# A change to a kernel

A Trainium2 kernel in Tile. Each change is traced through the code before it is run; then its result is given, and at the end why.

## The inputs

From the reference program:

~~~python
D_MODEL = 1024
BATCH = 1
SEQ = 512
DEPTH = 2
DEC_BATCH = 8
DEC_SEQ = 1
PAST_LEN = 2048
PAGE_SIZE = 128
N_A_LAYERS = DEPTH // 2
N_B_LAYERS = DEPTH - N_A_LAYERS
POOL_WINDOWS = (2, 4, 8, 16)
N_POOL_GROUPS = len(POOL_WINDOWS)
POOL_GROUP = D_MODEL // N_POOL_GROUPS
POOL_BUF = max(POOL_WINDOWS) - 1
N_HEADS = 16
N_KV = 4
HPG = N_HEADS // N_KV
HEAD_DIM = D_MODEL // N_HEADS
ROT_DIM = HEAD_DIM // 4
ROPE_THETA = 500000.0
L_CMP = 32
STRIDE = 16
CMP_PARTS = L_CMP // STRIDE
CMP_HIDDEN = 2 * HEAD_DIM
L_SEL = 64
SEL_RATIO = L_SEL // STRIDE
N_SEL = 16
WINDOW = 512
N_BRANCH = 3
D_FF = 4 * D_MODEL
NSA_QBLOCK = 32
RMS_EPS = 1e-6
NEG_INF = -1e30
FORCE_SCORE = 1e9
kernel_name = 'yoco_pool_nsa_step'
_drawn_inputs = setup_inputs
def setup_inputs(seed: int = 0) -> dict:
    key = jax.random.key(seed)
    ks = jax.random.split(key, 24)
    f32 = jnp.float32
    n_pages = PAST_LEN // PAGE_SIZE
    n_used = DEC_BATCH * n_pages
    n_pool = n_used + max(1, n_used // 4)
    win_buf = min(WINDOW, PAST_LEN)
    def nrm(k, shape, s=1.0):
        return jax.random.normal(k, shape, f32) * s
    page_table = jax.random.permutation(ks[6], n_pool)[:n_used].reshape(DEC_BATCH, n_pages).astype(jnp.int32)
    return {
        'x_prompt': nrm(ks[0], (BATCH, SEQ, D_MODEL)),
        'x_sample': nrm(ks[1], (DEC_BATCH, DEC_SEQ, D_MODEL)),
        'state_pool': nrm(ks[2], (N_A_LAYERS, DEC_BATCH, POOL_BUF, D_MODEL)),
        'cache_cmp_kv': nrm(ks[3], (n_pool, PAGE_SIZE, 2, N_KV, HEAD_DIM)),
        'cache_sel_kv': nrm(ks[4], (n_pool, PAGE_SIZE, 2, N_KV, HEAD_DIM)),
        'state_win_kv': nrm(ks[5], (DEC_BATCH, win_buf, 2, N_KV, HEAD_DIM)),
        'page_table': page_table,
        'norm_mix': 1.0 + nrm(ks[7], (DEPTH, D_MODEL), 0.05),
        'norm_ffn': 1.0 + nrm(ks[8], (DEPTH, D_MODEL), 0.05),
        'pool_w': nrm(ks[9], (N_A_LAYERS, N_POOL_GROUPS, POOL_GROUP, POOL_GROUP), POOL_GROUP ** -0.5),
        'pool_scale': 1.0 + nrm(ks[10], (N_A_LAYERS, D_MODEL), 0.1),
        'w_qg': nrm(ks[11], (N_B_LAYERS, D_MODEL, N_HEADS * HEAD_DIM + N_HEADS * N_BRANCH), D_MODEL ** -0.5),
        'w_o': nrm(ks[12], (N_B_LAYERS, N_HEADS * HEAD_DIM, D_MODEL), (N_HEADS * HEAD_DIM) ** -0.5),
        'norm_kv': 1.0 + nrm(ks[13], (D_MODEL,), 0.05),
        'w_kv': nrm(ks[14], (D_MODEL, N_BRANCH * 2 * N_KV * HEAD_DIM), D_MODEL ** -0.5),
        'cmp_pe': nrm(ks[15], (L_CMP, 2, HEAD_DIM), 0.1),
        'cmp_w1': nrm(ks[16], (2, L_CMP, HEAD_DIM, CMP_HIDDEN), (L_CMP * HEAD_DIM) ** -0.5),
        'cmp_w2': nrm(ks[17], (2, CMP_HIDDEN, HEAD_DIM), CMP_HIDDEN ** -0.5),
        'mlp_up': nrm(ks[18], (DEPTH, D_MODEL, D_FF), D_MODEL ** -0.5),
        'mlp_down': nrm(ks[19], (DEPTH, D_FF, D_MODEL), D_FF ** -0.5),
        'norm_final': 1.0 + nrm(ks[20], (D_MODEL,), 0.05),
    }
def setup_inputs(seed=0):
    import zlib
    import numpy as np
    out = dict(_drawn_inputs(seed))
    spreads = {}
    factors = {'cache_sel_kv': 3.282, 'cmp_pe': 3.359}
    for name, (base, spread) in spreads.items():
        noise = np.random.default_rng([zlib.crc32(name.encode()), seed]).standard_normal(out[name].shape)
        drawn = base * np.exp(spread * noise) if base else spread * noise
        out[name] = __import__('jax').numpy.asarray(drawn.astype(out[name].dtype))
    for name, factor in factors.items():
        out[name] = (out[name] * factor).astype(out[name].dtype)
    return out
~~~

## The kernel

This version passes the check below. Parts that the changes do not touch are left out, as marked.

~~~python
import concourse.bass as bass
import concourse.tile as tile
from concourse import mybir
from concourse.bass import ds
F32 = mybir.dt.float32
F32R = mybir.dt.float32r
BF16 = mybir.dt.bfloat16
I32 = mybir.dt.int32
AF = mybir.ActivationFunctionType
OP = mybir.AluOpType
AX = mybir.AxisListType
PSUM = bass.MemoryType.PSUM
P = 128
T = 512
DB = 8
NT = T + DB
NH = NT // 2
CT = 8
NPAGE = 16
# ... lines 20 to 23 left out
PERIOD, LATE, FIRST, SPREAD = 21.92, 87.71, 0, 0.90
BIAS = {"s0": 126.8, "s1": 1530.0, "s2": 706.1, "max0": 625.0, "max1": 112.7, "max2": -147.8, "exp0": 1016.1,
# ... lines 26 to 29 left out
        "v1EF": 190.6, "v1AB": -23.7, "v0AB": -663.7, "oh": -100.4, "ot": 429.9, "hi": 803.5, "lo": 144.1,
        "key": 1513.1, "top": 1424.0, "val": 3.2, "wt": -28.0, "soft": 213.6}
# ... lines 32 to 34 left out
KV_ORDER = (0, 1, 3, 2, 4, 5, 6, 7, 8, 9, 10, 13, 11, 12, 14, 15, 17, 19, 16, 20, 18)
# ... lines 36 to 43 left out
class Op:
    def __init__(self, eng, cost, run, after=(), bufs=(), due=1e9, lag=0.2, bias=0.0):
        self.bias = bias
        self.eng, self.cost, self.run, self.due, self.lag = eng, cost, run, due, lag
        self.after, self.bufs, self.end = [o for o in after if o], bufs, None
        for b in bufs:
            b.users.append(self)
def emit(ops, rings, taken=()):
    for o in reversed(ops):
        for p in o.after:
            p.due = min(p.due, o.due - o.cost - p.lag)
# ... lines 55 to 60 left out
    for q in queue.values():
        q.sort(key=lambda o: o.due - o.cost + o.bias)
    free = {e: 0.0 for e in queue}
    now = 0.0
    def start(o):
        t = now
        for p in o.after:
            if p.end is None:
# ... lines 69 to 71 left out
        for b in o.bufs:
            old = turns[b.kind]
            if b in old:
                continue
            x = len(old) + want.get(b.kind, 0) - rings[b.kind]
            want[b.kind] = want.get(b.kind, 0) + 1
            if x >= 0:
                for u in old[x].users:
                    if u.end is None:
# ... lines 81 to 83 left out
    while any(queue.values()):
        soon = []
        for e, q in queue.items():
# ... lines 87 to 90 left out
            for o in q:
                t = start(o)
                if t is None:
# ... lines 94 to 109 left out
class Job:
    after = None
    def __init__(self, pe=None, post=None, prep=None, loads=(), hook=None, free_prep=None, free_pe=None, bar=False):
        self.pe, self.post, self.prep, self.loads, self.hook, self.bar = pe, post, prep, loads, hook, bar
        self.free_prep, self.free_pe = free_prep or {}, free_pe or {}
def trunk(tc, a, o):
    nc = tc.nc
    a_in = a
    V, S, G, TE = nc.vector, nc.scalar, nc.gpsimd, nc.tensor
    pools = {}
    def pool(key, bufs=1, **kw):
        cm = tc.tile_pool(name=key, bufs=bufs, reuse_waits="tile", **kw)
        pools[key] = (cm, cm.__enter__())
        return pools[key][1]
    def close(*keys):
        for key in keys:
            pools.pop(key)[0].__exit__(None, None, None)
# ... lines 127 to 129 left out
    wp = pool("wp")
# ... lines 131 to 135 left out
    sums = [hd.tile([P, 16, 128], F32, name=f"sums{i}") for i in range(12)]
# ... lines 137 to 142 left out
    w2 = con.tile([P, 2, 2, 64], F32, name="w2")
# ... lines 144 to 155 left out
    def lo_of(out, x, hi):
        V.tensor_tensor(out, x, hi.bitcast(F32), op=OP.subtract)
    class W:
        def __init__(self, src, kt=8, m=128, hi=None, lo=None, home=lambda: (wp, 2)):
            self.src, self.kt, self.m, self.hi, self.lo, self.home = src, kt, m, hi, lo, home
        def load(self):
            self.raw = wp.tile([P, 8, 128], F32, name="wraw", bufs=3)
            nc.sync.dma_start(self.raw[:, 0:self.kt, 0:self.m], self.src)
        def parts(self):
            return [x[:, 0:self.kt, 0:self.m] for x in (self.raw, self.hi, self.lo)]
        def high(self):
            if self.hi is None:
                p, n = self.home()
                self.hi = p.tile([P, 8, 128], F32R, name="whi", bufs=n)
                self.lo = p.tile([P, 8, 128], F32R, name="wlo", bufs=n)
            raw, hi, _ = self.parts()
            S.activation(hi, raw, AF.Copy)
        def low(self):
            raw, hi, lo = self.parts()
            lo_of(lo, raw, hi)
        def split(self):
            self.high()
            self.low()
    def gemm(ps, w, xs, koff=0, m=128, cols=(0, 1)):
        n = len(xs)
        for k, (xh, xl) in enumerate(xs):
            for wt, x in ((w.hi, xh), (w.hi, xl), (w.lo, xh)):
                for i in cols:
                    TE.matmul(ps[0:m, i, 0:NH], wt[:, koff + k, 0:m], x[:, i * NH:(i + 1) * NH],
                              start=(k == 0 and wt is w.hi and x is xh), stop=(k == n - 1 and wt is w.lo))
    jobs = []
    room = {"w": 2, "craw": 4, "kvs": 0, "w2": 0}
    def run(js, ahead=1, done=0):
        n = len(js)
        queue = {k: [(i, f) for i, j in enumerate(js) for c, f in j.loads if c == k] for k in room}
        issued = {k: 0 for k in room}
        def pump():
            for k in room:
                q = queue[k]
                while issued[k] < len(q) and room[k] > 0:
                    q[issued[k]][1]()
                    issued[k] += 1
                    room[k] -= 1
        with_prep = [i for i, j in enumerate(js) if j.prep]
        bars = [i for i, j in enumerate(js) if j.bar]
        def preps(i):
# ... lines 202 to 209 stand in the diff
                done += 1
                for c, m in js[k].free_prep.items():
                    room[c] += m
                pump()
        late = {}
        pump()
        preps(-1)
        for i in range(n + 8):
            for f in late.pop(i, ()):
                f()
            if i >= n:
                continue
            j = js[i]
            if j.hook:
                for d in sorted(late):
                    for f in late.pop(d):
                        f()
                j.hook()
            pump()
            if j.pe:
                j.pe()
            if j.after:
                j.after()
            if j.post:
                for d, f in enumerate(j.post if isinstance(j.post, list) else [j.post]):
                    if f:
                        late.setdefault(i + 1 + d, []).insert(0, f)
            for k, m in j.free_pe.items():
                room[k] += m
            pump()
            preps(i)
    def view(ps):
        return ps[:, :, 0:NH]
    def tmp(name="tmp"):
        return st["tmp"].tile([P, NT], F32, name="tmp", bufs=2)
    st = {}
    def sq_acc(ct, rows=None):
# ... lines 247 to 249 left out
        q = tmp()
        S.activation(q, h[:, ct], AF.Square)
        V.tensor_add(accn, accn, q)
    def inv_rms(ps):
        S.preload_act_table_set(SETS)
        for i in range(2):
            sl = slice(i * NH, (i + 1) * NH)
            S.activation(rn[:, sl], ps[i][:, 0:NH], AF.Ln, bias=eps[:, 0:1])
            S.activation(rn[:, sl], rn[:, sl], AF.Exp, scale=-0.5)
    def norm_job(emit=lambda: None):
        box = {}
        def pe():
            for i in range(2):
                box[i] = st["aux"]()
                TE.matmul(box[i][:, 0:NH], onesm, accn[:, i * NH:(i + 1) * NH], start=True, stop=True)
# ... lines 265 to 267 left out
        return Job(pe=pe, post=post)
    def scaled(gi, ct):
        S.activation(xn[:, ct, 0], h[:, ct], AF.Copy, scale=gv[:, gi, ct:ct + 1])
        V.scalar_tensor_tensor(xn[:, ct, 1], h[:, ct], gv[:, gi, ct:ct + 1], xn[:, ct, 0].bitcast(F32), op0=OP.mult, op1=OP.subtract)
# ... lines 272 to 279 left out
    st["tmp"] = pa
# ... lines 281 to 291 left out
    def pe_bias(e):
        box = {}
        def pe():
            box["ps"] = pp.tile([P, 512], F32, name="aux", bufs=2)
            for p in range(2):
                for r in range(8):
                    TE.matmul(box["ps"][:, 0:1], w1u[e, p].raw[:, r], pe_sb[:, e, p, r:r + 1],
# ... lines 299 to 301 left out
        if e == 1:
            return Job(pe=pe, post=post, loads=[("craw", load_w1v)])
        return Job(pe=pe, post=post, loads=[("w", w1u[e, p].load) for p in range(2)], free_pe={"w": 2})
    def split_w1(e):
        for p in range(2):
            u = w1u[e, p]
            u.hi, u.lo = w1hi[:, 8 * p:8 * p + 8], w1lo[:, 8 * p:8 * p + 8]
            u.split()
        if e == 1:
            d = w1u[e, 0]
            V.tensor_tensor(d.raw, d.raw, w1u[e, 1].raw, op=OP.subtract)
            d.hi, d.lo = (pools["pf"][1].tile([P, 8, 128], F32R, name=f"wd{x}") for x in range(2))
            d.split()
# ... lines 315 to 318 left out
    def first_loads():
# ... lines 320 to 324 left out
        nc.sync.dma_start(w2, a["w2"])
        room["w"] += 1
    count = {"craw": 0, "chi": 0}
    def cmp_job(b, e, rq):
        box = cmpbox.setdefault((b, e), {})
        part = {}
        def load(c):
            p, bufs = (pools["pu"][1], 1) if e == 0 and b % 2 and c else (pa, 3)
            r = box["raw", c] = p.tile([P, 8, 8, 32], F32, name="craw", bufs=bufs)
            for i, pg in enumerate(pages(b * NPAGE + c * 8, 8)):
# ... lines 335 to 337 left out
        def prep():
            p = pools["pu"][1] if e == 0 and rq % 2 else pa
            hi = p.tile([P, 2, NPAGE, 32], F32R, name="chi", bufs=1)
            lo = p.tile([P, 2, NPAGE, 32], F32R, name="clo", bufs=1)
            for c in range(2):
                src = box["raw", c][:, :, 2 * rq:2 * rq + 2]
                hv = hi.rearrange("p r i s -> p i r s")[:, 8 * c:8 * c + 8]
                lv = lo.rearrange("p r i s -> p i r s")[:, 8 * c:8 * c + 8]
                S.activation(hv, src, AF.Copy)
                lo_of(lv, src, hv)
            part["hi"] = hi.rearrange("p r i s -> p r (i s)")
            part["lo"] = lo.rearrange("p r i s -> p r (i s)")
        def pe():
            if rq == 0:
                box["ps"] = pp.tile([P, 512], F32, name="hid", bufs=2)
            for r in range(2):
                for p in range(2):
                    wk = 8 * p + 2 * rq + r
                    for wt, x in ((w1hi, part["hi"]), (w1hi, part["lo"]), (w1lo, part["hi"])):
                        TE.matmul(box["ps"][:, 0:508], wt[:, wk], x[:, r, 4 * p:4 * p + 508],
                                  start=(rq == 0 and r == 0 and p == 0 and wt is w1hi and x is part["hi"]),
                                  stop=(rq == 3 and r == 1 and p == 1 and wt is w1lo))
# ... lines 360 to 364 left out
        def prep_pairs():
# ... lines 366 to 368 left out
            d = tmp()[:, 0:512].rearrange("p (r i s) -> p i r s", r=2, i=NPAGE)
            y = [pools["pf"][1].tile([P, 2, NPAGE, 16], F32R, name=n) for n in ("dhi", "dlo")]
            for c in range(2):
# ... lines 372 to 376 left out
                V.tensor_tensor(d[:, i], src[:, :, 0:4:2], src[:, :, 1:4:2], op=OP.subtract)
# ... lines 378 to 380 left out
            part["x"] = [t.rearrange("p r z i s -> p r z (i s)") for t in x]
            part["d"] = [t.rearrange("p r i s -> p r (i s)") for t in y]
        def pe_pairs():
            if rq == 0:
                box["ps"] = [pp.tile([P, 512], F32, name="hid", bufs=2) for _ in range(2)]
            (xh, xl), (dh, dl) = part["x"], part["d"]
            wd = w1u[1, 0]
            for r in range(2):
                k = 2 * rq + r
                for n, (out, wh, wl, h_, l_) in enumerate((
                        (box["ps"][0][:, 0:256], w1hi[:, k], w1lo[:, k], xh[:, r, 1], xl[:, r, 1]),
                        (box["ps"][0][:, 256:512], w1hi[:, 8 + k], w1lo[:, 8 + k], xh[:, r, 0], xl[:, r, 0]),
                        (box["ps"][1][:, 0:256], wd.hi[:, k], wd.lo[:, k], dh[:, r], dl[:, r]))):
                    for m, (wt, x) in enumerate(((wh, h_), (wh, l_), (wl, h_))):
                        TE.matmul(out, wt, x, start=(k == 0 and m == 0 and n != 1), stop=(k == 7 and m == 2),
                                  skip_group_check=True)
        def sum_pairs():
            o1, o2, m = box["ps"][0][:, 0:256], box["ps"][0][:, 256:512], box["ps"][1][:, 0:256]
            t, u = tmp(), tmp()
# ... lines 400 to 409 left out
        loads = [] if rq else [("craw", lambda: load(0)), ("craw", lambda: load(1))]
# ... lines 411 to 413 left out
        if e == 1:
            return Job(pe=pe_pairs, post=[sum_pairs, gelu_pairs] if rq == 3 else None, prep=prep_pairs, loads=loads, free_prep=frees)
        return Job(pe=pe, post=post, prep=prep, loads=loads, free_prep=frees)
    cmpbox = {}
    def cmp_finish(b, e):
        box = cmpbox[b, e]
        def pe():
            ps = pp.tile([P, 512], F32, name="aux", bufs=2)
            box["ps2"] = ps.rearrange("p (g n) -> p g n", g=4)
            for gh in range(2):
                TE.matmul(box["ps2"][64 * gh:64 * gh + 64, 0:2, 0:127], w2[:, e, 0], box["h"][:, 2 * gh:2 * gh + 2, 0:127],
                          start=True, stop=True, skip_group_check=True)
# ... lines 426 to 432 left out
        out = [Job(pe=pe, post=post)]
        if e == 1:
            def pe2():
                box["ps3"] = pp.tile([P, 512], F32, name="aux", bufs=2)
                for gl in range(2):
                    TE.transpose(box["ps3"][0:127, gl * 128:gl * 128 + 128], box["t"][:, gl, 0:127], ident)
            def post2():
                V.tensor_copy(cV[0:127, b, :], box["ps3"][0:127, 0:256])
            out.append(Job(pe=pe2, post=post2))
# ... lines 442 to 453 left out
    def take(n):
        out = []
        while n and fill:
            j = fill.pop(0)
            if isinstance(j, list):
# ... lines 459 to 465 left out
    up = pu.tile([P, CT, 16], F32, name="up")
    first_sq = []
    def first_norm():
        box = {}
        def pe():
            box["ps"] = [pp.tile([P, 512], F32, name="aux", bufs=2) for i in range(2)]
            for ct in range(CT):
                for i in range(2):
                    TE.matmul(box["ps"][i][:, 0:NH], onesm, first_sq[ct // 2][:, ct % 2, i * NH:(i + 1) * NH],
                              start=(ct == 0), stop=(ct == CT - 1))
        return Job(pe=pe, post=lambda: inv_rms(box["ps"]))
    def pool_steps(gi):
        w = 2 << gi
        c = slice(2 * gi, 2 * gi + 2)
        box = {}
        def rows(x):
            if x == 0:
                box["u"] = pu.tile([P, 2, 16 + NT], F32, name="u", bufs=2)
                V.memset(box["u"][:, :, 0:16], 0.0)
                box["s"], box["first"] = box["u"], 0
            V.scalar_tensor_tensor(box["u"][:, x, 16:], h[:, 2 * gi + x], gv[:, 0, 2 * gi + x:2 * gi + x + 1], rn, op0=OP.mult, op1=OP.mult)
        def level(lev):
            if lev == 0:
                G.tensor_copy(up[:, c], box["u"][:, :, T:T + 16])
                G.tensor_copy(us[:, c, :, 15], box["u"][:, :, 16 + T:])
                if gi == 3:
                    G.dma_start(o["pool_p"], up)
                    G.dma_start(o["pool_s"], us)
            d, s, first = 1 << lev, box["s"], box["first"]
            n = pu.tile([P, 2, 16 + T], F32, name="ws", bufs=2)
            V.tensor_add(n[:, :, first + d:], s[:, :, first + d:16 + T], s[:, :, first:16 + T - d])
            box["s"], box["first"] = n, first + d
        def means():
# ... lines 499 to 501 left out
            V.scalar_tensor_tensor(d[:, :, 0:T], s[:, :, 16:], 1.0 / w, u[:, :, 16:16 + T], op0=OP.mult, op1=OP.subtract)
            r = pu.tile([P, 2, DB], F32, name="wr", bufs=1)
            V.tensor_reduce(r, us[:, c, :, 16 - w:], axis=AX.X, op=OP.add)
            V.scalar_tensor_tensor(d[:, :, T:], r, 1.0 / w, u[:, :, 16 + T:], op0=OP.mult, op1=OP.subtract)
        return ([lambda: rows(0), lambda: rows(1)] + [lambda lev=lev: level(lev) for lev in range(gi + 1)]
                + [means, lambda: (S.activation(xn[:, c, 0], box["d"], AF.Copy), lo_of(xn[:, c, 1], box["d"], xn[:, c, 0]))])
    def mm_tile():
        return st["mm"].tile([P, 2, 512], F32, name="mm", bufs=2)
    st["mm"] = pmm
    def gemm_job(w, xs, post, koff=0, m=128, load=True, kind="w"):
        box = {}
        def pe():
            box["ps"] = mm_tile()
            gemm(box["ps"], w, xs() if callable(xs) else xs, koff, m)
        extra = dict(loads=[(kind, w.load)], prep=w.split, free_prep={kind: 1}) if load else {}
        posts = post if isinstance(post, list) else [post]
        return Job(pe=pe, post=[f and (lambda f=f: f(box["ps"])) for f in posts], **extra)
    pool_w = [W(a["pw"][i]) for i in range(2)]
    def pool_post(ct):
        def post(ps):
            V.scalar_tensor_tensor(halves(h[:, ct]), view(ps), gv[:, 6, ct:ct + 1], halves(h[:, ct]), op0=OP.mult, op1=OP.add)
        return post
    def pool_unit(ct):
        gi = ct // 2
        xs = (lambda: [(xn[:, 2 * gi + k, 0], xn[:, 2 * gi + k, 1]) for k in range(2)])
        j = gemm_job(pool_w[ct // 4], xs, pool_post(ct), koff=2 * (ct % 4), load=(ct % 4 == 0))
# ... lines 528 to 539 left out
    jobs[-1].prep = lambda: split_w1(0)
    units = iter([pool_unit(ct) for ct in range(CT)])
    steps = iter([lambda: squares((0, 1)), lambda: squares((2, 3))] + [f for gi in range(4) for f in pool_steps(gi)])
    for c in LAYER:
# ... lines 544 to 547 left out
        elif c == "u":
            jobs.append(next(units))
        else:
            p, f = jobs[-1].post, next(steps)
            if isinstance(p, list):
# ... lines 553 to 555 left out
    def open_f():
        consts()
        close("pu")
        pool("pf")
    def mlp_jobs(l, filler, done, before=lambda: None):
        ap, kind = {}, "w2" if l else "w"
# ... lines 562 to 565 left out
        at = {}
        def up_post(f):
            def post(ps):
                r = tmp()
# ... lines 570 to 576 left out
        def down_post(q, ct):
            def post(ps):
                V.tensor_add(halves(h[:, ct]), halves(h[:, ct]), view(ps))
                if q == 3:
                    done(ct)
            return post
        js, units = [], []
        for q in range(4):
            if l and q:
                js += [j for i in range(4) for j in seven_jobs(q, i, at, ap)]
            for f in range(8 if not (l and q) else 0):
                js.append(gemm_job(W(a["up"][l, 8 * q + f]), xpairs, up_post(8 * q + f), kind=kind))
                if not l and q in (1, 2):
                    js[-1].after = lambda x=("wink", "winv")[q - 1], b=f: S.dma_start(o[x][b], a_in[x][b])
                if q == f == 0:
                    js[-1].post.insert(0, None)
                    js[-1].after = lambda: (before(), open_a())
                    units.append(js[-1])
                    js.append(norm_job())
                else:
                    units.append(js[-1])
                if l and 1 <= f <= 4:
                    units[-1].post[0] = lambda x=units[-1].post[0], ct=2 * f - 2: (x(), [normed(c) for c in (ct, ct + 1)])
                js += filler()
            for ct in range(CT):
                xs = (lambda q=q: [(at[8 * q + k][:, 0], at[8 * q + k][:, 1]) for k in range(8)])
                if l and q == 3:
                    continue
                js.append(gemm_job(W(a["down"][l, q, ct]), xs, down_post(q, ct), kind=kind))
                units.append(js[-1])
                if l and not q and ct < 7:
                    js[-1].post[0] = lambda x=js[-1].post[0], ct=ct: (x(), moving(ct))
                js += filler()
        if l:
            js.append(Job(hook=open_z))
# ... lines 612 to 618 stand in the diff
    def sum_steps(n):
# ... lines 620 to 638 stand in the diff
        xs = pool("xs")
        sv["X"] = xs.tile([P, 7, 2, 4, NH], F32R, name="X")
        sv["xt"] = con.tile([P, CT, NT], F32, name="h")
        sv["n"] = 0
    def open_z():
        close("xs")
        pool("wz")
    def normed(ct):
        V.scalar_tensor_tensor(sv["xt"][:, ct], h[:, ct], gv[:, 3, ct:ct + 1], rn, op0=OP.mult, op1=OP.mult)
    def moving(i):
        x = sv["xt"].rearrange("p (k c) (h n) -> p k h c n", k=2, h=2)
        B = [[x[:, k, i] for i in range(2)] for k in range(2)]
        if i == 3:
            V.tensor_tensor(B[0][0], B[0][1], B[0][0], op=OP.subtract)
        elif i == 4:
            V.tensor_tensor(B[0][1], B[1][1], B[0][1], op=OP.subtract)
        elif i == 5:
            V.tensor_tensor(B[1][1], B[1][1], B[0][0], op=OP.subtract)
        elif i == 6:
            V.tensor_tensor(B[1][0], B[1][0], B[1][1], op=OP.subtract)
        src = (B[0][0], B[1][0], B[1][1], B[0][0], B[0][1], B[1][1], B[1][0])[i]
        S.activation(sv["X"][:, i, 0], src, AF.Copy)
        lo_of(sv["X"][:, i, 1], src, sv["X"][:, i, 0])
    def ring():
        n = sv["n"]
        sv["n"] += 1
        if n % 4 < 2:
            return [wp.tile([P, 8, 128], F32R, name=x, bufs=2) for x in ("whi", "wlo")]
        if n == 2:
            sv["dead"] = con.tile([P, 4, 2, NT], F32R, name="h").rearrange("p t z n -> p t (z n)")
        return [sv["dead"][:, 2 * (n % 4 - 2) + i, 0:1024].rearrange("p (k n) -> p k n", n=128) for i in range(2)]
    def seven_jobs(q, i, at, ap):
        f = 8 * q + 2 * i
        box = {}
        class D:
            def __init__(self, src, n=8):
                self.src, self.n = src, n
            def load(self):
                self.raw = wp.tile([P, 8, 128], F32, name="wraw", bufs=3)
                nc.sync.dma_start(self.raw[:, 0:self.n], self.src)
            def split(self):
                if self.n == 8:
                    self.hi, self.lo = ring()
                else:
                    self.hi, self.lo = (pools["xs"][1].tile([P, 4, 128], F32R, name=x) for x in ("dhi", "dlo"))
# ... lines 684 to 711 stand in the diff
        def pe4():
            times(A22, 0, 6, box["e"], first=False)
# ... lines 714 to 728 stand in the diff
            S.activation(r[:, NH:], r[:, NH:], AF.Relu)
            squares(0)
        def c21():
            r = box["r"][1]
            V.tensor_tensor(r[:, 0:NH], box["e"], box["u2"], op=OP.add)
            S.activation(r, r, AF.Relu)
            squares(1)
        def squares(x):
            r = box["r"][x]
            t = at[f + x] = ap["p"].tile([P, 2, NT], F32R, name="at", bufs=8)
            S.activation(t[:, 0], r, AF.Square)
# ... lines 740 to 752 stand in the diff
        def unit(ct, i):
            sl = slice(i * NH, (i + 1) * NH)
            box = {}
            def pe():
                box["ps"] = mm_tile()
                gemm(box["ps"], ws[ct], xs(), cols=(i,))
            def post():
                V.tensor_add(h[:, ct, sl], h[:, ct, sl], box["ps"][:, i, 0:NH])
                if ct == 0:
                    S.activation(accn[:, sl], h[:, ct, sl], AF.Square)
                    return
                sq[i] = tmp()
                S.activation(sq[i][:, sl], h[:, ct, sl], AF.Square)
                if ct < CT - 1:
                    V.tensor_add(accn[:, sl], accn[:, sl], sq[i][:, sl])
                if i and ct in ahead:
                    S.activation(h[:, ct, sl], h[:, ct, sl], AF.Copy, scale=gv[:, 5, ct:ct + 1])
            extra = {} if i else dict(loads=[("w2", ws[ct].load)], prep=ws[ct].split, free_prep={"w2": 1})
            return Job(pe=pe, post=post, **extra)
        def norm(i):
            sl = slice(i * NH, (i + 1) * NH)
            box = {}
            def pe():
                box["ps"] = st["aux"]()
                TE.matmul(box["ps"][:, 0:NH], onesm, accn[:, sl], start=True, stop=False)
                TE.matmul(box["ps"][:, 0:NH], onesm, sq[i][:, sl], start=False, stop=True)
            def post():
                S.activation(rn[:, sl], box["ps"][:, 0:NH], AF.Ln, bias=eps[:, 0:1])
                S.activation(rn[:, sl], rn[:, sl], AF.Exp, scale=-0.5)
            def rows(c):
                for ct in (c, c + 1):
                    if i and ct in ahead:
                        G.tensor_tensor(h[:, ct, sl], h[:, ct, sl], rn[:, sl], op=OP.mult)
# ... lines 786 to 788 left out
            steps = [lambda c=c: rows(c) for c in range(0, CT, 2)]
            return Job(pe=pe, post=[lambda: (post(), [f() for f in steps])] if i else [post] + steps)
        for i in range(2):
            js += [unit(ct, i) for ct in range(CT)]
        js.insert(CT + 1, norm(0))
        return js + [norm(1)]
# ... lines 795 to 798 left out
    def spill():
        G.dma_start(hsave, h)
    kb = {}
    def open_b():
        close("pf", "pa")
# ... lines 804 to 807 left out
        G.memset(kb["V2c"].bitcast(F32), 0.0)
# ... lines 809 to 811 left out
        st["tmp"] = rp
# ... lines 813 to 816 left out
        for e in range(2):
            G.memset(kb["X2"][e][:, :, :, 32].bitcast(F32), 0.0)
    SHUF = [(i + 8) % 16 if i < 16 else i for i in range(32)]
    rope_on = iter(KV_ROPE)
    def rope_parts(ps):
        out, t = st["tmp"].tile([P, NT], F32, name="kt", bufs=4), tmp()
        V.stream_shuffle(halves(t), view(ps), SHUF)
        V.tensor_tensor(halves(out), view(ps), halves(kb["rope"][:, 0]), op=OP.mult)
        (V if next(rope_on) else G).tensor_tensor(t, t, kb["rope"][:, 1], op=OP.mult)
# ... lines 826 to 833 left out
    def kv_post(br, e, gl):
        box = {}
        def keys(z, g, part):
            return kb["Kd"][64 * z:64 * z + 64, g, part, 32:].rearrange("p (k b n) -> p b k n", k=4, b=2)[:, br % 2]
        def tiles(x):
            return x.rearrange("p (k n) -> p k n", k=4)
        def evac(ps):
# ... lines 841 to 843 left out
            t = kb["vt", br, gl] = box["t"] = st["tmp"].tile([P, NT], F32, name="kt", bufs=4)
            V.tensor_tensor(halves(t), view(ps), halves(rn), op=OP.mult)
        def first(ps):
# ... lines 847 to 849 left out
            G.dma_start(o["kv"][br, e, gl], t)
            if br == 0:
                if gl == 0:
                    kb["Xf", e] = pools["ktmp"][1].tile([P, 8, 32, 4], F32, name="Xf", bufs=2)
# ... lines 854 to 856 left out
            elif e == 0:
                for s in range(2):
                    S.activation(keys(s, 2 * s + gl, 0), tiles(t[64 * s:64 * s + 64, 0:T]), AF.Copy)
                G.tensor_copy(kb["KN"][:, br - 1, gl], t[:, T:])
        def second(ps):
# ... lines 862 to 866 left out
            elif e == 0:
                for s in range(2):
                    lo_of(keys(s, 2 * s + gl, 1), tiles(t[64 * s:64 * s + 64, 0:T]), keys(s, 2 * s + gl, 0))
                    for part in range(2):
                        G.dma_start(keys(1 - s, 2 * s + gl, part), keys(s, 2 * s + gl, part))
        return [evac, first, second]
    def vt_job(br, gl):
        box = {}
        def pe():
            t = kb["vt", br, gl]
            box["ps"] = st["aux"]()
            for k in range(4):
                TE.transpose(box["ps"][:, 128 * k:128 * k + 128], t[:, 128 * k:128 * k + 128], ident)
            box["pn"] = st["aux"]("hid")
            TE.transpose(box["pn"][0:DB, 0:128], t[:, T:], ident)
# ... lines 882 to 887 left out
        return Job(pe=pe, post=post)
    def pcmp_jobs(e):
        box = {}
        ws = [W(a["w1"][e, p]) for p in range(2)]
        def part(p):
            def pe():
                if p == 0:
                    box["ps"] = pp.tile([P, 512], F32, name="hid", bufs=2)[:, 0:256].rearrange("p (c n g) -> p c n g", c=2, n=32)
                for r in range(8):
                    for wt in (ws[p].hi, ws[p].lo):
                        TE.matmul(box["ps"], wt[:, r], kb["X2"][e][:, r, :, p:p + 32],
                                  start=(p == 0 and r == 0 and wt is ws[p].hi), stop=(p == 1 and r == 7 and wt is ws[p].lo))
            def post():
                if p == 0:
                    return
                t = pools["ktmp"][1].tile([P, 32, 4], F32, name="ph", bufs=2)
                S.activation(t, box["ps"][:, 1], AF.Copy)
                V.tensor_add(t, t, box["ps"][:, 0])
                if e == 0:
                    box["h"] = pools["ktmp"][1].tile([P, 4, 32], F32, name="ph", bufs=2)
                    S.activation(box["h"], t.rearrange("p n g -> p g n"), AF.Gelu_apprx_tanh, bias=bias_pe[:, e:e + 1])
                    return
                box["h"] = pools["ktmp"][1].tile([P, 4, 4, 32], F32, name="phv", bufs=1)
                for x in range(4):
                    S.activation(box["h"][:, :, x], t.rearrange("p n g -> p g n"), AF.Gelu_apprx_tanh, bias=bias_pe[:, e:e + 1])
            return Job(pe=pe, post=post, loads=[("w", ws[p].load)], prep=ws[p].split, free_prep={"w": 1})
        def pe2():
            ps = box["ps2"] = st["aux"]()
            if e == 0:
                TE.matmul(ps[:, 0:128], w2[:, 0].rearrange("p z d -> p (z d)"), box["h"].rearrange("p g n -> p (g n)"), start=True, stop=True)
            else:
                for g in range(4):
                    TE.matmul(ps[:, 64 * g:64 * g + 64], box["h"][:, g].rearrange("p x n -> p (x n)"), w2[:, 1, 0], start=True, stop=True, skip_group_check=True)
        def post2():
            ps = box["ps2"]
            if e == 0:
                src = ps[:, 0:128].rearrange("p (g n) -> p g n", g=4)
                hi, lo = kb["Kd"][:, :, 0, 0:32], kb["Kd"][:, :, 1, 0:32]
            else:
                for i in range(2):
                    r = slice(64 * i, 64 * i + 32)
                    src = ps[r, 0:256].rearrange("p (g n) -> p g n", g=4)
                    hi, lo = kb["V2c"][r, i, :, 0:64], kb["V2c"][r, i, :, 64:128]
                    S.activation(hi, src, AF.Copy)
                    lo_of(lo, src, hi)
                return
            S.activation(hi, src, AF.Copy)
            lo_of(lo, src, hi)
        return [part(0), part(1)], Job(pe=pe2, post=post2)
# ... lines 937 to 943 left out
    def spill():
        G.dma_start(hsave, h)
# ... lines 946 to 948 left out
    jobs.append(Job(hook=open_b))
# ... lines 950 to 953 left out
    ck0.post = [ck0.post, spill]
    side = [k[0], norm_job(rope_rn), *k[1:6], ck0, k[6], ck1, k[7], cv0, cke, vt_job(1, 0), k[8], cv1, k[9], vt_job(1, 1), cve, k[10], k[11]]
    for x, d in zip(k, KV_LATER):
        x.post = delayed(x.post, d)
    js = [side[x] for x in KV_ORDER]
    [x for x in js if x in k][-1].after = lambda: [scaled(1, ct) for ct in range(CT)]
    jobs += js
    def open_q():
# ... lines 962 to 967 left out
        G.memset(kb["Qpad"], 0.0)
# ... lines 969 to 978 left out
    def q_steps(t):
        gl, j = divmod(t, 4)
        box = {}
# ... lines 982 to 991 left out
        def new():
# ... lines 993 to 998 left out
        def low(s):
            r, x = slice(64 * s, 64 * s + 64), slice(64 - 64 * s, 128 - 64 * s)
            lo_of(QOt(t)[x, s, 0:T], box["q"][r, 0:T], QOt(t)[r, s, 0:T])
        return evac, turn, high, new, low
    def q_post(t):
        evac, turn, high, new, low = q_steps(t)
# ... lines 1005 to 1010 left out
        box = {}
# ... lines 1012 to 1030 left out
        return Job(pe=pe, post=post)
    hd_of = lambda t, s: ((2 * s + t // 4) * 4 + t % 4)
    def s_jobs(t, s):
# ... lines 1034 to 1036 left out
        def job(pe_of, tiles, todo_of, off):
# ... lines 1038 to 1046 left out
                    Ps[i] = ab["P", t, s, i] = ring.tile([P, 256 * (i + 1)], F32, name=f"P{i}", bufs=1)
# ... lines 1048 to 1072 left out
            def sums():
# ... lines 1074 to 1089 left out
        def pair(x):
# ... lines 1091 to 1093 left out
        def pe01(sc, Q, K):
            X, Y = sc[:, 0], sc[:, 1]
# ... lines 1096 to 1105 left out
        def pe2(sc, Q, K):
            X, Y = sc[:, 0], sc[:, 1]
# ... lines 1108 to 1112 left out
        def pe3(sc, Q, K):
            X, Y = sc[:, 0], sc[:, 1]
# ... lines 1115 to 1126 left out
    jobs.append(Job(hook=open_q))
    jobs.append(gemm_job(W(a["wg"], m=48), xpairs, gate_post, m=48))
    def early(k):
        pe, maxima, weights, sums, scale = scores[0][k][1]
        return Job(pe=pe, post=[maxima, weights, lambda: (sums(), scale())])
    for x, d in zip(qs[:-1], Q_LATER):
        x.post = delayed(x.post, d)
    js = [vt_job(2, 0), qs[0], gate_job(), vt_job(2, 1), qs[1], early(2), qs[2], early(1), qs[3], early(0)] + qs[4:]
# ... lines 1135 to 1142 left out
    jobs.append(Job(hook=open_c))
# ... lines 1144 to 1154 left out
    def t_steps(t, s, p, kind):
        box = {}
# ... lines 1157 to 1168 left out
                pt = wp.tile([P, 1024], F32R, name="whi", bufs=2)
# ... lines 1170 to 1172 left out
        def low():
            lo_of(box["lo"], box["ps"][:, 0:n], box["hi"])
        return pe, high, low
    def pv_steps(t, s):
        g = 2 * s + t // 4
        def pe(p, kinds):
            if ab.get("pvn") != (t, s):
                ab["pv"], ab["pvn"] = ab["ps"].tile([P, 512], F32, name="pv", bufs=1), (t, s)
            first, last = kinds == "EF", kinds == "AB"
# ... lines 1182 to 1199 left out
        box = {}
# ... lines 1201 to 1207 left out
        def add():
# ... lines 1209 to 1211 left out
        def low():
            lo_of(QOt(t)[:, 1, 0:T], box["ot"], QOt(t)[:, 0, 0:T])
# ... lines 1214 to 1223 left out
        G.iota(lane, pattern=[[0, 1]], base=0, channel_multiplier=1)
# ... lines 1225 to 1249 left out
        box = {}
# ... lines 1251 to 1262 left out
    def sc_imp():
        box = {}
# ... lines 1265 to 1271 left out
        def sums():
# ... lines 1273 to 1280 left out
        def pair(out, op):
# ... lines 1282 to 1301 left out
        box = {}
# ... lines 1303 to 1311 left out
            return wp.tile([P, 2, 2, 256], F32, name="wraw", bufs=3)
        return sb["p"].tile([P, 2, 2, 256], F32, name="kvs", bufs=3)
    def fetch(box, z, q, c, cache, window):
        k = ((c * 2 + z) * 2 + q) * 4
        by_sp = 4 - q
        def load():
# ... lines 1318 to 1359 left out
        box = {}
# ... lines 1361 to 1390 left out
    def sv_cmp():
        box = {}
# ... lines 1393 to 1398 left out
        def pe2():
# ... lines 1400 to 1422 left out
    def sc_vnew():
        box = {}
# ... lines 1425 to 1430 left out
        def pe2():
# ... lines 1432 to 1436 left out
            V.tensor_tensor(t, sb["sv"].rearrange("p z (g d) -> p (z g) d", g=4),
                            sb["cs"][:, 1060:1068, None].to_broadcast([P, 8, 64]), op=OP.mult)
            os = sb["os"] = sb["p"].tile([P, 64], F32, name="sos")
            V.tensor_reduce(os, t.rearrange("p c d -> p d c"), axis=AX.X, op=OP.add)
        def pe3():
# ... lines 1442 to 1451 left out
        def low():
            for i, QO in enumerate(kb["QO"]):
                lo_of(QO[:, :, 1, T:], box["x"][:, 4 * i:4 * i + 4], QO[:, :, 0, T:])
# ... lines 1455 to 1461 left out
    def attend(wos):
        ops = []
        def op(eng, cost, run, after=(), bufs=(), **kw):
            ops.append(Op(eng, cost, run, after, bufs, **kw))
            return ops[-1]
        def last_queries():
            _, turn, high, new, low = last_q
# ... lines 1469 to 1478 left out
        taken, pbuf, before, turn = [], {}, None, {}
        for n, hd in enumerate(heads):
            t, s = hd
            due = PERIOD * (n + 1) + LATE
# ... lines 1483 to 1485 left out
            last = {}
            if n == 0:
                taken += [b for k in range(3) for b in kbuf[k]]
            for k in (2, 1, 0) if n else ():
                pe, maxima, weights, sums, scale = scores[n][k][1]
# ... lines 1491 to 1497 left out
            pe, copy, add, high, low = pv_steps(t, s)
# ... lines 1499 to 1520 left out
        line = []
        def pe_op(w, cost, run, after=(), bufs=(), **kw):
# ... lines 1523 to 1526 left out
        def loads(c, z, cache, window, box):
            out, bufs = [], []
            for q in range(2):
                load, rest = fetch(box, z, q, c, cache, window)
# ... lines 1531 to 1545 left out
        pe, post = sc_new()
        a = pe_op(0.5, 0.52, pe, [opened], bufs=[tok])
        new = op("DVE", 0.26, post, [a], [tok])
        tok = Buf("sv")
        pe, copy, steps = sc_imp()
# ... lines 1551 to 1555 left out
        pe, post = sc_mask()
# ... lines 1557 to 1580 left out
        pe, post, pe2 = sv_cmp()
# ... lines 1582 to 1584 left out
        sv = Buf("sv")
        first = pe_op(0.5, 0.97, pe2, [a] + [maxes[c] for c in range(10)], [x, sv])
# ... lines 1587 to 1595 left out
        pe, post, pe2, post2, pe3, post3, high, low = sc_vnew()
# ... lines 1597 to 1610 left out
        for n, w in enumerate(wos):
            x = op("SP", 0.6, w.load, halfs, lag=3.0, due=PERIOD * len(heads))
            if n < 2:
                hi, lo = Buf("hi"), Buf("lo")
# ... lines 1615 to 1641 left out
    jobs.append(Job(hook=open_d))
# ... lines 1643 to 1647 left out
    jobs.append(Job(hook=lambda: close("qp", "kv", "smp")))
# ... lines 1649 to 1673 left out
    out["up"] = c(tiles(i["mlp_up"]))
# ... lines 1675 to 1705 left out
        at = (288, 256, 608, 576)[q]
# ... lines 1707 to 1755 left out
~~~

## The check

Each version is built for the chip and then run in the instruction-level simulator with its race detector on. The run must end, and the outputs must be finite and agree with the reference within bounds. A version can fail by a data race, a semaphore race, a deadlock, NaN or inf, wrong values, a read of memory that it has not written, or a refusal by the build. The simulator fills memory that was never written with NaN and refuses most reads of bytes that still belong to an earlier tile. Tile gives a tile its slot at its first write; tiles of one tag take their slots in the order in which the code first writes them, while other ready work may be reordered; a deadlock over slots is found when the kernel is built.

## Change 1, to the kernel above

~~~diff
--- before.py
+++ after.py
@@ -202,8 +202,8 @@
             nonlocal done
             while bars and bars[0] <= i:
                 bars.pop(0)
-            due = ahead - sum(k > i for k in with_prep[:done])
-            for k in with_prep[done:done + due]:
+            due = getattr(js[max(i, 0)], "ahead", ahead) - sum(k > i for k in with_prep[:done])
+            for k in with_prep[done:done + max(due, 0)]:
                 if bars and k > bars[0]:
                     break
                 js[k].prep()
@@ -612,7 +612,7 @@
             js += last_quarter(xs)
         else:
             steps = [sum_steps(n) for n in range(48)]
-            for j, old, new in zip(units[4:], [()] + steps, [x[:1] for x in steps] + [()]):
+            for j, old, new in zip(units[4:], [()] * 2 + steps, [x[:1] for x in steps] + [()] * 2):
                 j.post.append(lambda fs=(*old[1:], *new[:1]): [f() for f in fs])
         js.append(Job(hook=lambda: close(*["wz"] * l, "ap")))
         return js
@@ -620,19 +620,18 @@
         pair, j = divmod(n, 4)
         box = {}
         def load():
-            box["w"] = pools["pf"][1].tile([P, 2, 2, 128], F32, name="sraw", bufs=1)
+            box["w"] = pools["pf"][1].tile([P, 2, 2, 128], F32, name="sraw", bufs=2)
             src = a["up"][1, 8 + 2 * pair:10 + 2 * pair].rearrange("f p (h j) n -> p f h j n", h=2)[:, :, :, j]
             for f in range(2):
                 G.dma_start(box["w"][:, f], src[:, f])
         def add():
-            w, x = box["w"], pools["pf"][1].tile([P, 4, 128], F32, name="sout", bufs=1)
-            box["x"] = x
-            V.tensor_tensor(x[:, 0], w[:, 1, 0], w[:, 1, 1], op=OP.add)
-            V.tensor_tensor(x[:, 1], w[:, 0, 0], w[:, 1, 0], op=OP.subtract)
-            V.tensor_tensor(x[:, 2], x[:, 0], w[:, 0, 0], op=OP.subtract)
-            V.tensor_tensor(x[:, 3], w[:, 0, 1], x[:, 2], op=OP.subtract)
+            w = box["w"]
+            V.tensor_tensor(w[:, 1, 1], w[:, 1, 0], w[:, 1, 1], op=OP.add)
+            V.tensor_tensor(w[:, 1, 0], w[:, 0, 0], w[:, 1, 0], op=OP.subtract)
+            V.tensor_tensor(w[:, 0, 0], w[:, 1, 1], w[:, 0, 0], op=OP.subtract)
+            V.tensor_tensor(w[:, 0, 1], w[:, 0, 1], w[:, 0, 0], op=OP.subtract)
         def store():
-            G.dma_start(sums[pair].rearrange("p (s j) n -> p s j n", j=4)[:, :, j], box["x"])
+            G.dma_start(sums[pair].rearrange("p (s j) n -> p s j n", j=4)[:, :, j], box["w"].rearrange("p f h n -> p (f h) n"))
         return load, add, store
     sv = {}
     def open_x():
@@ -684,28 +683,27 @@
                 S.activation(self.hi, self.raw[:, 0:self.n], AF.Copy)
                 lo_of(self.lo, self.raw[:, 0:self.n], self.hi)
         s_ = sums[4 * (q - 1) + i].rearrange("p (g k) n -> p g k n", g=2)
-        S13, A1, S24, A22 = D(s_[:, 0]), D(a["up"][1, f]), D(s_[:, 1]), D(a["up"][1, f + 1][:, 4:8], 4)
+        S24, A1, S13, A22 = D(s_[:, 0]), D(a["up"][1, f]), D(s_[:, 1]), D(a["up"][1, f + 1][:, 4:8], 4)
         def small(name):
             return pools["xs"][1].tile([P, NH], F32, name=name)
         def times(w, k0, x, out, first=True, last=True):
-            for k in range(4):
-                for wt, part in ((w.hi, 0), (w.hi, 1), (w.lo, 0)):
-                    TE.matmul(out, wt[:, k0 + k], sv["X"][:, x, part, k], start=(first and k == 0 and wt is w.hi and part == 0),
-                              stop=(last and k == 3 and wt is w.lo), skip_group_check=True)
-        def pe5():
-            t, u = mm_tile(), None
-            box["c"], box["a"] = t[:, 0, 0:NH], t[:, 1, 0:NH]
-            times(S13, 0, 3, box["c"])
+            for n, (wt, k, part) in enumerate([(w.hi, k, part) for k in range(4) for part in (0, 1)] + [(w.lo, k, 0) for k in range(4)]):
+                TE.matmul(out, wt[:, k0 + k], sv["X"][:, x, part, k], start=first and n == 0, stop=last and n == 11,
+                          skip_group_check=True)
         def pe1():
+            t = mm_tile()
+            box["a"], box["b"] = t[:, 0, 0:NH], t[:, 1, 0:NH]
             times(A1, 0, 0, box["a"])
         def pe6():
+            times(S24, 0, 5, box["b"])
+        def pe5():
             t = mm_tile()
-            box["b"], box["e"] = t[:, 0, 0:NH], t[:, 1, 0:NH]
-            times(S24, 0, 5, box["b"])
+            box["c"], box["e"] = t[:, 0, 0:NH], t[:, 1, 0:NH]
+            times(S13, 4, 3, box["c"])
+        def pe7():
+            times(S13, 0, 4, box["e"])
         def pe2():
             times(A1, 4, 1, box["a"], first=False)
-        def pe7():
-            times(S13, 4, 4, box["e"])
         def pe3():
             box["d"] = st["aux"]()[:, 0:NH]
             times(S24, 4, 2, box["d"])
@@ -714,15 +712,17 @@
         def keep1():
             box["p1"] = small("p1")
             S.activation(box["p1"], box["a"], AF.Copy)
-        def common():
-            box["u2"], box["u4"] = small("u2"), small("u4")
+        def u2():
+            box["u2"] = small("u2")
             V.tensor_tensor(box["u2"], box["b"], box["p1"], op=OP.add)
+        def u4():
+            box["u4"] = small("u4")
             V.tensor_tensor(box["u4"], box["c"], box["u2"], op=OP.add)
+        def c22():
+            box["r"] = [tmp(), tmp()]
+            V.tensor_tensor(box["r"][1][:, NH:], box["e"], box["u4"], op=OP.add)
         def c11():
-            box["r"] = [tmp(), tmp()]
             S.activation(box["r"][0][:, 0:NH], box["a"], AF.Relu)
-        def c22():
-            V.tensor_tensor(box["r"][1][:, NH:], box["e"], box["u4"], op=OP.add)
         def c12():
             r = box["r"][0]
             V.tensor_tensor(r[:, NH:], box["d"], box["u4"], op=OP.add)
@@ -740,13 +740,13 @@
             S.activation(r, r, AF.Square)
         def low(x):
             lo_of(at[f + x][:, 1], box["r"][x], at[f + x][:, 0])
-        def job(pe, w, *post):
-            return Job(pe=pe, post=list(post), **(dict(loads=[("w2", w.load)], prep=w.split, free_prep={"w2": 1}) if w else {}))
-        def nothing(j):
-            j.prep = lambda: None
+        def job(pe, w, *post, ahead=3 if i < 3 else 2):
+            j = Job(pe=pe, post=list(post), **(dict(loads=[("w2", w.load)], prep=w.split, free_prep={"w2": 1}) if w else {}))
+            j.ahead = ahead
             return j
-        return [job(pe5, S13), job(pe1, A1, keep1), job(pe6, S24, common), job(pe2, A22, c11), nothing(job(pe7, None, c22)),
-                job(pe3, None, c12, lambda: low(0)), job(pe4, None, *((c21, lambda: low(1)) if i < 3 else (lambda: (c21(), low(1)),)))]
+        return [job(pe1, A1, keep1), job(pe6, S24, u2), job(pe5, S13, u4), job(pe7, None, c22), job(pe2, None, c11),
+                job(pe3, None, c12, lambda: low(0)),
+                job(pe4, A22, *((c21, lambda: low(1)) if i < 3 else (lambda: (c21(), low(1)),)))]
     def last_quarter(xs):
         ws = [W(a["down"][1, 3, ct], **({} if ct < 2 else dict(home=lambda: (pools["wz"][1], CT - 2)))) for ct in range(CT)]
         js, sq, ahead = [], {}, (3, 5)
~~~

### Trace

1. The diff, hunk by hunk.
 - `preps`: the look-ahead comes from `js[max(i, 0)].ahead` where set, else from the argument; the slice is clamped at zero.
 - `mlp_jobs`: each sum step's add and store come two units after its load.
 - `sum_steps`: `sraw` goes from `bufs=1` to 2, `sout` goes away, the four results are written in place, and the store reads `w`.
 - `seven_jobs`: `S24` and `S13` swap halves of `s_`; `times` reorders twelve matmuls; pe1, pe6, pe5, pe7, pe2, pe3, pe4 is the new order; the PSUM pairs become (a, b) and (c, e).
 - Posts: `common` is split into `u2` and `u4`; `box["r"]` is allocated in `c22`.
 - `job`: `nothing` goes away; `ahead` is 3 for units 0 to 2, else 2; `A22` moves to the last job. `ring()` is untouched.

2. Is the in-place sum right? Call the inputs w00, w01, w10, w11. Line one writes w10+w11 into w11 (old x0). Line two writes w00-w10 into w10 (x1); w10 has already been read by line one. Line three writes x0-w00 into w00 (x2), and line two has read w00. Line four writes w01-x2 into w01 (x3). Each output covers exactly an input's own elements, all in SBUF fp32 on the Vector engine. The formulas match the old ones.

3. Does the stored order agree with the readers? `p f h n -> p (f h) n` gives x2, x3, x1, x0 for s = 0 to 3. With j inner, `s_[:, 0]` holds x2 in k 0..3 and x3 in k 4..7, and `s_[:, 1]` holds x1 then x0. `pe6` reads S24 at 0 (x2) and `pe3` at 4 (x3). `pe5` reads S13 at 4 (x0), and `pe7` at 0 (x1). Before, these four read the same sums. The index swap closes.

4. Does the shifted zip lose a step? `steps` has 48 entries; both lists now have 50. In layer 0 `units` has 64 jobs, so 60 follow the slice. Trip 0 loads 0, trip 1 loads 1, trip 2 runs add and store 0 then load 2, trip 47 runs 45 and loads 47, and trip 49 runs add and store 47. Load n follows store n-2, so two slots are enough. Bytes: one `sraw` is 2·2·128·4 = 2048 per partition and the old `sout` was 2048, so the total is unchanged.

5. PSUM groups and posts. `mm_tile` has two indices of 512 fp32, each one 2 KiB bank. a, b, c and e each hold their own bank, so `start` for b does not clear a's bits. pe1 starts a, and pe2 continues it with `first=False`; pe7 starts e, and pe4 continues it. In `times`, n = 0 is hi, k = 0, part 0 and n = 11 is lo, k = 3, so start and stop sit on the first and last matmul. `keep1` is emitted at the next job, before pe2 adds to a. `u2` needs p1 and b, `u4` needs c and u2, and both are emitted after their producers. `c22` is emitted at the job after pe7, before pe4 changes e, and allocates `r` before `c11` uses it. This closes.

6. Weight ring. `D.split` calls `ring()` for the three eight-row weights; `A22` takes `dhi`/`dlo`. Unit u thus takes n = 3u (A1), 3u+1 (S24), 3u+2 (S13). n % 4 of 0 or 1 gives tagged `whi`/`wlo` tiles; 2 gives `dead[:, 0:2]`, 3 gives `dead[:, 2:4]`. The dead parts are views of one tile, so no slot turn protects an old weight there. Within q = 1: unit 0 takes n = 0, 1, 2; unit 1 has A1 n = 3, S24 n = 4, S13 n = 5; unit 2 has A1 n = 6, S24 n = 7, S13 n = 8. Twelve per quarter keeps the phase for q = 2 and 3. n = 3 and n = 7 are the same bytes, `dead[:, 2:4]`.

7. When is n = 7 written relative to the last read of n = 3? Number the quarter's jobs 7u + 0..6. Jobs with a prep are 7u+0, +1, +2 and +6. For unit 1: 7 (A1), 8 (S24), 9 (S13), 13 (A22); for unit 2: 14 (A1), 15 (S24), 16 (S13).
 - After job 7, `ahead` is 3: outstanding are 8, 9, 13.
 - After job 8: 9, 13, 14; A1 of unit 2 takes n = 6, over n = 2, whose last reader was pe7 of unit 0. Fine.
 - After job 9: 13 and 14 are outstanding, `due` = 3 - 2 = 1, so `js[15].prep()` runs. That is S24 of unit 2, n = 7: `S.activation(self.hi, ...)` and `lo_of(self.lo, ...)` write `dead[:, 2:4]`.
 - Job 11 is pe2 of unit 1: `times(A1, 4, 1, box["a"], first=False)`. It reads `w.hi` and `w.lo` of n = 3 after that write in code order.

8. Could something hold back job 15's prep? A bar between would; `seven_jobs` sets none, and no filler stands between the four units. `room["w2"]` limits loads, not preps, and each prep frees one and pumps. The Tile dependency follows code order, so the write of n = 7 is ordered after pe1 of unit 1 and before pe2: ordered, hence no race, but the wrong contents. The bytes are written and belong to the same tile, so no read refusal either.

9. Unit 0 has the same pattern with tagged tiles: n = 4 is prepped after job 2, while pe2 at job 4 still reads n = 0. There the new `whi` tile's first write waits for the release of the old one, which includes pe2. pe2 needs only A1, X and `keep1`, none of which needs n = 4. No cycle shows. Unit 2 repeats the damage: after its job 2 (job 16), S24 of unit 3, n = 10, is written over n = 6, A1 of unit 2, before pe2 at job 18.

10. Size of the error: in unit 1 rows 4..7 of A1 are replaced by x3 rows of unit 2's sums in the second half of a's contraction. That half goes into `c11`, finite and squared after Relu, for 128 features over half of the tokens, in every quarter q = 1..3, and again in unit 2. It reaches h through the down projection at full scale.

11. Forecast: the sums, the zip and the PSUM regrouping hold. The raised look-ahead overruns the four-deep ring at its untagged half, certain on every schedule because code order itself puts the overwrite first. No slot cycle is seen at build time. The expected first failure is finite outputs that differ from the reference.

Verdict before the run: it gives wrong values (chance of passing: 6 in 100).

### Result

The version deadlocked.

~~~text
DeadlockException: Deadlock detected!
Tile whi_14147 (needed by I-14149, InstActivation from kernel.py::683) is waiting for a slot of tag 'whi' (without tag= or offset=, a tile's tag is its name) of pool 'wp' (bufs=2); all of that tag's slots are held by whi_14024, whi_14083.
Tile wraw_14151 (needed by I-14152, InstDMACopy from kernel.py::677) is waiting for a slot of tag 'wraw' (without tag= or offset=, a tile's tag is its name) of pool 'wp' (bufs=3); all of that tag's slots are held by wraw_14106, wraw_14112, wraw_14130.
If the tiles on a line above must be live at the same time, raise bufs= for their tag or give some of them another tag.
  line 1742, in kernel: with tile.TileContext(nc) as tc:
~~~

## Trying a fix

The first line of the message is `D.split` waiting for a `whi`; the second, a `wraw` load issued after that split, follows from it. Recounting instructions backwards fits unit 0 of q = 1: `whi_14024` is A1 (n = 0), `whi_14083` is S24 (n = 1), and `whi_14147` is unit 1's S24 (n = 4), split after `pe5`. With `ahead` 3, only A22 and the next A1 are outstanding there. A1's slot needs `pe2`, two jobs later in the code. Step 9 saw this order and passed it; the build does not. Step 7's overwrite of n = 3 by n = 7 is the same slip in `dead`. The new `ahead` and the later `pe2` set it off. A repair that leaves `ring()` untouched can emit each next S24 split after `pe2`. Limiting look-ahead after `pe5` and `pe7` mends both halves of the ring.

~~~diff
--- before.py
+++ after.py
@@ -745,5 +745,5 @@
             j.ahead = ahead
             return j
-        return [job(pe1, A1, keep1), job(pe6, S24, u2), job(pe5, S13, u4), job(pe7, None, c22), job(pe2, None, c11),
+        return [job(pe1, A1, keep1), job(pe6, S24, u2), job(pe5, S13, u4, ahead=2), job(pe7, None, c22, ahead=2), job(pe2, None, c11),
                 job(pe3, None, c12, lambda: low(0)),
                 job(pe4, A22, *((c21, lambda: low(1)) if i < 3 else (lambda: (c21(), low(1)),)))]
~~~

The next S24 is now split after `pe2`, and the next S13 after `pe4`, which follows `pe3`. Those are the last readers of n - 4 in both cases; the next A1 replaces an S13 already used. So n = 4, 7, 10 no longer come early. No tile or byte is added, and `dhi` still turns after `pe4`. Unit 3 keeps 2 throughout. The main risk is a value or slot fault in the unprinted lines that the build stop hid. Chance of passing: 86 in 100.

The patched version passed the check.

The run confirms that the look-ahead after `pe5` and `pe7` decides the build stop, and the checked values agree; the patched version was not run on a chip. The patch cures the order in both halves of the ring, though no run tested the `dead` half alone. It gives up the third prep in flight after those two jobs in units 0 to 2. The numbers in the message place the stop in unit 0 of q = 1: counted back from `whi_14147`, they match `pe5`, the prep of unit 1's A1 with the load `wraw_14130`, `pe6`, and the preps of A22 and S13. They also fit a look-ahead of 2 before unit 0, although the call of `run` is not printed.

## Why change 1 failed

The order that is safe in both halves of the ring puts the split of n + 4, in the code, after the last reader of n. For `dead` the shared bytes require it. For tagged tiles a split written while all of the tag's slots are held waits for a slot until the last reader of one of the holders has run, and it deadlocks when no such reader can be issued before the split. The printed lines do not show which further edge kept `pe2` from issuing at the build.

Before the change, both A1 jobs stood among the first four of a unit, and a job with an empty prep took a place in the look-ahead, so splits stayed close to their readers.

On a chip. The build stops while the instructions are being ordered, so no program exists and nothing reaches a chip.

The trace in hindsight. Step 9 reached the exact place and closed it with "No cycle shows". It assumed that a later reader would be issued around the waiting activation, and checked only the data inputs of `pe2`. The printed counts gave the warning: `bufs=2`, two tiles each with a reader still to come, and a third written ahead of those readers in the code. Step 11 repeated the error with "No slot cycle is seen at build time".

The overwrite in steps 6 to 8 follows from the code, but its wrong values were never computed, since the build stops first. The patched version lacks this fault too: its `ahead=2` after `pe5` and `pe7` holds those preps back until after `pe2`. The verdict was right that the version fails and wrong about which failure shows first.

To carry over. When a change raises a prep look-ahead or lengthens a weight's use, list for each ring slot the last reader and the next split in code order. A split into a full tag that stands before that reader should be treated as a likely build deadlock, and one into an untagged view as an overwrite.
